# A change to a kernel

A Trainium2 kernel in Tile. Each change is traced through the code before it is run; then its result is given, and at the end why.

## The inputs

From the reference program:

~~~python
D_MODEL = 1024
BATCH = 1
SEQ = 256
DEPTH = 2
D_FF = 2816
EPS = 1e-6
FOURIER_GROUPS = 8
FOURIER_GROUP_DIM = 128
FOURIER_WIDTH = FOURIER_GROUPS * FOURIER_GROUP_DIM
DIL_PAIRS = ((128, 1), (512, 4), (2048, 16))
DIL_HEADS_PER_GROUP = 2
DIL_HEAD_DIM = 64
DIL_HEADS = DIL_HEADS_PER_GROUP * len(DIL_PAIRS)
DIL_WIDTH = DIL_HEADS * DIL_HEAD_DIM
DIL_OUT_WIDTH = DIL_HEADS_PER_GROUP * DIL_HEAD_DIM
DIFF_HEADS = 4
DIFF_HEAD_DIM = 64
DIFF_QK_WIDTH = DIFF_HEADS * 2 * DIFF_HEAD_DIM
DIFF_V_DIM = 2 * DIFF_HEAD_DIM
DIFF_V_WIDTH = DIFF_HEADS * DIFF_V_DIM
SUBLN_EPS = 1e-5
Q_BLOCK = 128
IN_WIDTH = FOURIER_WIDTH + 3 * DIL_WIDTH + 2 * DIFF_QK_WIDTH + DIFF_V_WIDTH
N_BRANCHES = 3
NUM_BUCKETS = 32
MAX_DISTANCE = 1024
N_BIAS_HEADS = DIL_HEADS + DIFF_HEADS
NEG_INF = -1e30
DEPTH_2 = 1
MOBA_HEADS = 8
MOBA_HEAD_DIM = 128
MOBA_WIDTH = MOBA_HEADS * MOBA_HEAD_DIM
MOBA_BLOCK = 256
MOBA_TOPK = 3
MOBA_QCHUNK = 32
ROPE_DIM = MOBA_HEAD_DIM // 4
ROPE_THETA = 500000.0
def setup_inputs(seed=0):
    out = dict(first_inputs(seed))
    for name, value in second_inputs(seed + 1).items():
        if name != "x":
            out[name + "_2"] = value
    return out
def setup_inputs(seed=0):
    import zlib
    import numpy as np
    out = dict(_drawn_inputs(seed))
    spreads = {}
    factors = {}
    for name, (base, spread) in spreads.items():
        noise = np.random.default_rng([zlib.crc32(name.encode()), seed]).standard_normal(out[name].shape)
        drawn = base * np.exp(spread * noise) if base else spread * noise
        out[name] = jnp.asarray(drawn.astype(out[name].dtype))
    for name, factor in factors.items():
        out[name] = (out[name] * factor).astype(out[name].dtype)
    return out
~~~

## The kernel

This version passes the check below. Parts that the changes do not touch are left out, as marked.

~~~python
import math
import numpy as np
import concourse.bacc as bacc
import concourse.bass as bass
import concourse.tile as tile
from concourse import mybir
from concourse.bass_utils import run_bass_kernel_spmd
FT = mybir.dt.float32
FR = mybir.dt.float32r
I32 = mybir.dt.int32
AF = mybir.ActivationFunctionType
OP = mybir.AluOpType
AX = mybir.AxisListType
PSUM = bass.MemoryType.PSUM
S, D, L = 256, 1024, 2
DFF = 2816
# ... lines 17 to 22 stand in the diff
    return [(w, k, c0, c1) for k in range(lo, hi)]
def first_interleaved(w, blocks):
    return [ks(w, 4 * h, 4 * h + 4, a, b) for h in range(2) for a, b in blocks]
def ffn_chunks(g, u, d):
    out = []
    for j in range(6):
        a, b = 512 * j, min(512 * j + 512, DFF)
        if j == 0:
            out += [ks(w, 4 * h, 4 * h + 4, a, b) for h in range(2) for w in (g, u)]
        elif j < 5:
            out += [ks(w, 4 * h, 4 * h + 4, a, b) for w in (g, u) for h in range(2)]
        else:
# ... lines 35 to 43 left out
def mixer_chunks(l):
# ... lines 45 to 51 left out
    out.append([(b, 0, 0, 512), (b, 0, 512, 1024)])
# ... lines 53 to 55 left out
def second_chunks():
# ... lines 57 to 61 left out
    out.append(ks(w, 0, 8, 6144, 6272))
# ... lines 63 to 77 left out
def constants():
    f = np.float32
    c = {}
    c["ident"] = np.eye(128, dtype=f)
# ... lines 82 to 119 left out
    c["fold"] = np.concatenate([np.eye(64, dtype=f)] * 2)
    c["before"] = (s < t).astype(f)
    c["slots"] = np.ascontiguousarray(np.broadcast_to(np.arange(SL, dtype=f), (128, SL)))
# ... lines 123 to 126 left out
def layout(a):
    o = {}
    parts = []
    for ch in dense_chunks():
        rows = [a[w][l][128 * k:128 * k + 128, c0:c1] for (w, l), k, c0, c1 in ch]
        parts.append(np.concatenate(rows, 1).ravel())
    o["dense"] = np.concatenate(parts)
    o["ada"] = np.ascontiguousarray(a["w_ada_2"][0].reshape(8, 128, 6, 1024).transpose(2, 0, 1, 3))
# ... lines 135 to 142 left out
    o["exp_bias_out"] = np.ascontiguousarray(a["b_exp_out_2"][0])
    o["x"] = np.ascontiguousarray(a["x"][0].reshape(2, 128, D).transpose(1, 0, 2))
# ... lines 145 to 158 left out
    o["router"] = np.ascontiguousarray(a["w_router_2"][0].reshape(8, 128, NE).transpose(1, 0, 2))
    o["b_router"] = np.ascontiguousarray(a["b_router_2"][0])
    o["final_norm"] = np.ascontiguousarray(a["final_norm_w_2"])
    o.update(constants())
    return {"d_" + k: v for k, v in o.items()}
def build(tc, I, out, tap=None, stop=None, start=None):
    nc = tc.nc
    I = {k[2:]: v for k, v in I.items()}
    V, A, T, G, SP = nc.vector, nc.scalar, nc.tensor, nc.gpsimd, nc.sync
# ... lines 168 to 176 left out
    def bcast_row(ap, n, off=0):
        return bass.AP(tensor=ap.tensor, offset=ap.offset + off, ap=[[0, 128], [1, n]])
    def rep(ap, n, axis):
        dims = [list(d) for d in ap.ap]
        dims.insert(axis, [0, n])
        return bass.AP(tensor=ap.tensor, offset=ap.offset, ap=dims)
    opened = {}
    def enter(name, bufs, **kw):
        p = pool(name, bufs, **kw)
        opened[name] = p
        return p.__enter__()
    def leave(*names):
        for n in names:
            opened.pop(n).__exit__(None, None, None)
    con = enter("con", 1)
# ... lines 192 to 195 left out
    x = con.tile([128, 2, D], FT, name="x")
    for t in range(2):
        SP.dma_start(x[:, t], I["x"][:, t])
    ident = const("ident", I["ident"], [128, 128])
    gains = const("gains", I["gains"], [128, 6, 8])
    ones = con.tile([128, 128], FT, name="ones")
    V.memset(ones, 1.0)
    mhalf = con.tile([128, 8], FT, name="mhalf")
    V.memset(mhalf, -0.5)
    table = tc.dram_tile([10, 512], FT, name="table")
    tables = tc.dram_tile([128, 5120], FT, name="tables")
    poswgt = tc.dram_tile([2, 128, 2, NE], FT, name="poswgt")
    mods = tc.dram_tile([4, D], FT, name="mods")
    class Stream:
        def __init__(self, chunks, raw, hl, names, ahead=2):
            self.ch, self.raw, self.hl = chunks, raw, hl
            self.nraw, self.ahead = names, ahead
# ... lines 213 to 223 stand in the diff
        def convert(self):
            i = self.c
            r, w = self.R.pop(i), self.ch[i][1]
            h = self.hl.tile([128, 2048], FR, name="wh")
            lo = self.hl.tile([128, 2048], FR, name="wl")
            A.activation(h[:, :w], r[:, :w], AF.Copy)
            V.tensor_tensor(lo[:, :w], r[:, :w], h[:, :w], OP.subtract)
# ... lines 231 to 242 stand in the diff
            return self.C.pop(self.u - 1)
    def split(hi, lo, src, scale=None):
        if scale is None:
            A.activation(hi, src, AF.Copy)
            V.tensor_tensor(lo, src, hi, OP.subtract)
        else:
            A.activation(hi, src, AF.Copy, scale=scale)
            V.scalar_tensor_tensor(lo, src, scale, hi, op0=OP.mult, op1=OP.subtract)
    def prod(ps, xh, xl, wh, wl, start, stop_):
        T.matmul(ps, lhsT=xh, rhs=wh, start=start, stop=False)
        T.matmul(ps, lhsT=xh, rhs=wl, start=False, stop=False)
        T.matmul(ps, lhsT=xl, rhs=wh, start=False, stop=stop_)
    def mm_tok(ps, X, W, pieces, w, last, mid=None):
        xh, xl = X
        wh, wl = W
        for t in range(2):
            if t == 1 and mid:
                mid()
            for k, o in pieces:
                sl = slice(128 * t, 128 * t + 128)
                prod(ps[t][:, :w], xh[:, k, sl], xl[:, k, sl], wh[:, o:o + w], wl[:, o:o + w],
                     k == 0, k == last)
    def rms_power(o, ss, scale, eps):
        V.tensor_scalar(o, ss, scale, eps, op0=OP.mult, op1=OP.add)
        n = o.shape[-1]
        G.tensor_tensor(o, o, mhalf[:, :n], op=OP.pow)
    try:
        dense = []
        off = 0
        for ch in dense_chunks():
            w = width(ch)
            dense.append((bass.AP(tensor=I["dense"].tensor, offset=I["dense"].offset + off, ap=[[w, 128], [1, w]]), w))
            off += 128 * w
        for e in range(NE + 1):
            for j in range(4):
                if e < NE:
                    dense += [(I["exp_in"][e, j, h], 2048) for h in range(2)]
                if e:
                    dense.append((I["exp_out"][e - 1, j // 2, j % 2], 2048))
        raw = enter("raw", RAW)
# ... lines 283 to 291 stand in the diff
        psT = enter("psT", 2, space=PSUM)
        def bank(name="mm"):
            return psA.tile([128, 512], FT, name=name, tag="mm")
        def tbank(name="tp"):
            return psT.tile([128, 512], FT, name=name, tag="tp")
        def two(tile_, k):
            return tile_[:, k:k + 2].rearrange("p a b -> p (a b)")
        def chunk4(h, w=512):
            return [(4 * h + i, w * i) for i in range(4)]
        ada = {"cols": con.tile([128, 2, 8], FT, name="ada_cols")}
        def side_steps():
# ... lines 303 to 315 left out
            V.tensor_tensor(dm, p[:10, :], dm, OP.add)
# ... lines 317 to 321 left out
            def load(i):
                if i < 96:
                    s, k = divmod(i, 8)
                    tiles[i] = adp.tile([128, 512], FT, name="ada_w")
                    SP.dma_start(tiles[i], I["ada"][s // 2, k][:, 512 * (s % 2):512 * (s % 2) + 512])
            load(0)
            load(1)
            for s in range(12):
                acc = ad1.tile([128, 512], FT, name="ada_acc")
                for k in range(8):
                    w = tiles.pop(8 * s + k)
                    if k == 0:
                        V.tensor_scalar(acc, w, c[:, 0:1], None, op0=OP.mult)
                    else:
                        V.scalar_tensor_tensor(acc, w, c[:, k:k + 1], acc, op0=OP.mult, op1=OP.add)
# ... lines 337 to 339 left out
                if s < 4:
# ... lines 341 to 344 left out
                    V.tensor_tensor(ada["cols"][:, s // 2, sl], p[:, :4], bc[:, s // 2, sl], OP.add)
                else:
# ... lines 347 to 350 left out
                    V.tensor_tensor(row, p[0:1, :], row, OP.add)
                    G.dma_start(mods[s // 2 - 2:s // 2 - 1, sl], row)
                yield
        def new_xt():
            return (xtp.tile([128, 8, S], FR, name="xth"), xtp.tile([128, 8, S], FR, name="xtl"))
        def turned(src, k, n=2):
            p = tbank()
            for i in range(n):
                for t in range(2):
                    T.transpose(p[:, 256 * i + 128 * t:256 * i + 128 * t + 128],
                                src[:, t, 128 * (k + i):128 * (k + i) + 128], ident)
            return p
        def make_xt(X, src, half, gcol=None):
            for k in (4 * half, 4 * half + 2):
                p = turned(src, k)
                if gcol is None:
                    split(two(X[0], k), two(X[1], k), p)
                else:
                    for i in range(2):
                        split(X[0][:, k + i], X[1][:, k + i], p[:, 256 * i:256 * i + 256],
# ... lines 371 to 376 left out
        def rms_of(ss, eps, name="rstd", pre=None):
            r = sm.tile([128, 2], FT, name=name)
            V.tensor_tensor(r, ss[:, 0:2], ss[:, 2:4], OP.add)
            if pre is not None:
                for _ in range(2):
                    V.tensor_tensor(r, r, pre, OP.mult)
            rms_power(r, r, 1.0 / D, eps)
            return r
        class Norm:
            def __init__(self, gcol):
                self.g = gcol
                self.X = new_xt()
                self.ss = sm.tile([128, 4], FT, name="ss")
            def half(self, h):
                make_xt(self.X, x, h, self.g)
# ... lines 392 to 394 left out
        def ffn(norm, next_gain):
            X = norm.X
            with pool("ffn", 1) as fp, pool("ffw", 2) as fw:
                hT = (fp.tile([128, 22, S], FR, name="hth"), fp.tile([128, 22, S], FR, name="htl"))
                pend = None
                def turn(j, w, h):
                    for c in range(0, w // 128, 2):
                        p = turned(h, c)
                        split(two(hT[0], 4 * j + c), two(hT[1], 4 * j + c), p)
                for j in range(6):
# ... lines 405 to 407 left out
                    def silu():
                        for t in range(2):
                            A.activation(s[:, t, :w], pg[t][:, :w], AF.Silu, scale=norm.r[:, t:t + 1])
                    def step(ps, lo, n):
                        mm_tok(ps, X, get(), [(lo + i, w * i) for i in range(n)], w, 7)
                    if j == 0:
                        step(pg, 0, 4)
                        norm.half(1)
                        pu = [bank("u") for _ in range(2)]
                        step(pu, 0, 4)
                        step(pg, 4, 4)
                        silu()
                        step(pu, 4, 4)
                    elif j < 5:
                        step(pg, 0, 4)
                        turn(*pend)
                        step(pg, 4, 4)
                        silu()
                        pu = [bank("u") for _ in range(2)]
                        step(pu, 0, 4)
                        step(pu, 4, 4)
                    else:
                        step(pg, 0, 8)
                        turn(*pend)
                        silu()
                        pu = [bank("u") for _ in range(2)]
                        step(pu, 0, 8)
# ... lines 435 to 441 left out
                for c in range(11):
                    W = get()
                    part = tiles[4 * c:4 * c + 4]
                    for n in range(2):
# ... lines 446 to 451 left out
                        if pcs[-1][0] == 21:
                            sl = slice(512 * n, 512 * n + 512)
                            for t in range(2):
                                V.scalar_tensor_tensor(x[:, t, sl], ps[t], 0.5, x[:, t, sl],
                                                       op0=OP.mult, op1=OP.add)
                    if c == 0:
                        turn(*pend)
# ... lines 459 to 461 left out
        class Steps:
            def __init__(self, units):
                self.units, self.live = list(units), []
            def step(self):
                if self.units:
                    self.live.append(self.units.pop(0))
                for u in list(self.live):
                    if next(u, "end") == "end":
                        self.live.remove(u)
                return bool(self.units or self.live)
        def mixer(l, norm, next_gain):
            X = norm.X
            lam_init = 0.8 - 0.6 * math.exp(-0.3 * l)
            mp = enter("mx", 1)
# ... lines 476 to 485 left out
            sg = mp.tile([128, 1], FT, name="subln")
            G.dma_start(sg, I["subln"][:, l])
            fo = enter("fourier", 1)
            fw = enter("fouw", 2)
# ... lines 490 to 493 left out
            ds_ = (fo.tile([128, 2, 256], FR, name="dsh"), fo.tile([128, 2, 256], FR, name="dsl"))
            dc_ = (fo.tile([128, 256], FR, name="dch"), fo.tile([128, 256], FR, name="dcl"))
            ain = (fo.tile([128, 2, D], FR, name="ah"), fo.tile([128, 2, D], FR, name="al"))
            def after_first():
                norm.half(1)
                dg = sm.tile([128, 2, 128], FT, name="diag")
                for t in range(2):
                    V.tensor_scalar(dg[:, t], ident, norm.r[:, t:t + 1], None, op0=OP.mult)
# ... lines 502 to 544 left out
            for g in range(0, 14, 2):
                W = get()
# ... lines 547 to 566 left out
            zb = enter("zb", 2)
# ... lines 568 to 581 left out
            def dil_unit(s, qt):
# ... lines 583 to 585 left out
                lo = aw.tile([128, 3, 256], FT, name="dlog", tag="lo")
# ... lines 587 to 605 left out
                po = bank("dpv")
# ... lines 607 to 612 left out
            def diff_unit(h, qt):
# ... lines 614 to 619 left out
                lo = aw.tile([128, 2, 256], FT, name="flog", tag="lo")
# ... lines 621 to 641 left out
                po = bank("fpv")
# ... lines 643 to 739 left out
        def second_mixer():
            p2 = enter("p2", 1)
# ... lines 742 to 751 left out
            xg = s0.tile([128, 2, D], FT, name="xg", tag="oa")
            ss = s0.tile([128, 4], FT, name="ssx")
            sg = s0.tile([128, 4], FT, name="ssg")
# ... lines 755 to 764 left out
            X = new_xt()
# ... lines 766 to 803 left out
            def turn():
                if pend:
                    nat, dst, n = pend.pop(0)
                    for c in (0, 2):
                        p = turned(nat, c)
                        A.activation(two(dst, 4 * n + c), p, AF.Copy)
# ... lines 810 to 824 left out
            for dst in (kT, mv):
                for n in range(2):
# ... lines 827 to 833 left out
                    else:
                        for t in range(2):
                            A.activation(mv[:, t, 512 * n:512 * n + 512], ps[t], AF.Copy)
            turn()
            tap("mqT", qT)
            mw = enter("mobaw", 2)
            sc = 128 ** -0.5
            def moba_unit(h):
# ... lines 842 to 845 left out
                V.tensor_tensor(e[:, 0:128], p[:, 0:128], causal, OP.add)
                V.tensor_copy(e[:, 128:256], p[:, 128:256])
                V.tensor_tensor(e[:, 256:384], p[:, 256:384], causal, OP.add)
                f = mw.tile([128, 8], FT, name="mf")
                V.tensor_reduce(f[:, 0:1], e[:, 0:128], axis=AX.X, op=OP.max, negate=True)
                V.tensor_reduce(f[:, 1:2], e[:, 128:384], axis=AX.X, op=OP.max, negate=True)
                V.tensor_scalar(f[:, 0:2], f[:, 0:2], sc, None, op0=OP.mult)
                A.activation(e[:, 0:128], e[:, 0:128], AF.Exp, scale=sc, bias=f[:, 0:1], accum_out=f[:, 2:3])
                A.activation(e[:, 128:384], e[:, 128:384], AF.Exp, scale=sc, bias=f[:, 1:2], accum_out=f[:, 3:4])
# ... lines 855 to 857 left out
                for i in range(3):
                    T.transpose(pt[:, 128 * i:128 * i + 128], e[:, 128 * i:128 * i + 128], ident)
                pT = mw.tile([128, 3, 128], FT, name="mpT")
                A.activation(pT.rearrange("p a b -> p (a b)"), pt[:, :384], AF.Copy)
                yield
                po = bank("mpv")
                hs = slice(128 * h, 128 * h + 128)
                T.matmul(po[:, 0:128], lhsT=pT[:, 0], rhs=mv[:, 0, hs], start=True, stop=True)
                for i in range(2):
                    T.matmul(po[:, 128:256], lhsT=pT[:, 1 + i], rhs=mv[:, i, hs], start=i == 0, stop=i == 1)
                for t in range(2):
                    V.tensor_scalar(oa[:, t, hs], po[:, 128 * t:128 * t + 128], f[:, 4 + t:5 + t], None, op0=OP.mult)
            att = Steps([moba_unit(h) for h in range(8)])
            QK = p2.tile([128, 4, 2, S], FT, name="gqk", tag="r0")
            gv = p2.tile([128, 2, D], FT, name="gv", tag="r1")
            lg = (p2.tile([128, 2, 512], FR, name="lgh"), p2.tile([128, 2, 512], FR, name="lgl"))
            gmask = p2.tile([128, 7, 128], I32, name="gmask")
            G.dma_start(gmask, I["gla_mask"])
            gwt = p2.tile([17, 512], FT, name="gwt")
            G.dma_start(gwt, I["gla_gate"])
            gl = p2.tile([17, S], FT, name="gl")
            V.memset(gl, 1.0)
            for g in range(0, 8, 2):
                W = get()
                p = bank("gqk")
                for i in range(2):
                    for k in range(8):
                        o = 1024 * i + 128 * k
                        prod(p[:, 256 * i:256 * i + 256], W[0][:, o:o + 128], W[1][:, o:o + 128],
                             X[0][:, k], X[1][:, k], k == 0, k == 7)
                att.step()
                hh = g % 4
                A.activation(QK[:, hh:hh + 2, 1 if g < 4 else 0], p.rearrange("p (a b) -> p a b", a=2), AF.Copy,
                             scale=sc if g < 4 else 1.0)
            W = get()
            p = bank("glow")
            for k in range(8):
                prod(p[:, :S], W[0][:, 128 * k:128 * k + 128], W[1][:, 128 * k:128 * k + 128],
                     X[0][:, k], X[1][:, k], k == 0, k == 7)
            V.tensor_copy(gl[0:16], p[0:16, :S])
            att.step()
            lsw = enter("lsw", 1)
            for t in range(2):
# ... lines 901 to 905 left out
                V.scalar_tensor_tensor(ab, mn, 2.0, pz, op0=OP.mult, op1=OP.subtract)
                A.activation(ab, ab, AF.Exp)
                A.activation(ab, ab, AF.Ln, bias=1.0)
                V.tensor_tensor(mn, mn, ab, OP.subtract)
                split(lg[0][:, t], lg[1][:, t], mn, 1.0 / 16)
            leave("lsw")
            for n in range(2):
                ps = [bank("gv") for _ in range(2)]
                for h in range(2):
                    mm_tok(ps, X, get(), chunk4(h), 512, 7)
                    att.step()
                for t in range(2):
                    A.activation(gv[:, t, 512 * n:512 * n + 512], ps[t], AF.Copy)
            while att.step():
                pass
            tap("oa", oa)
            oaT = (p2.tile([128, 8, S], FR, name="oah"), p2.tile([128, 8, S], FR, name="oal"))
            for h in range(2):
                make_xt(oaT, oa, h)
            leave("mobaw", "moban", "moba")
            GP = enter("gla", 1)
            gw = enter("glaw", 2)
            ob = GP.tile([128, 2, D], FT, name="ob")
            gr = GP.tile([128, 2, D], FT, name="gr")
            z = GP.tile([128, 2, 2 * D], FT, name="z2")
            obs = GP.tile([128, 8], FT, name="obs")
            nw = GP.tile([128, 256], FT, name="gnw")
            G.dma_start(nw, bcast_row(I["gla_norm"], 256))
            cross = {}
            def gla_unit(h, t):
# ... lines 936 to 961 left out
                if t == 1:
                    px = tbank()
                    T.matmul(px[:, 0:128], lhsT=cross[h], rhs=E[:, 7], start=True, stop=True)
                    A.activation(Sc[:, 1], px[:, 0:128], AF.Copy)
                V.tensor_tensor(Sc[:, 0], p[0][:, 0:128], ident, OP.mult)
# ... lines 967 to 971 left out
                po = bank("go")
                T.matmul(po[:, :256], lhsT=Sc[:, 0], rhs=gv[:, t, vs], start=True, stop=t == 0)
                if t == 1:
                    T.matmul(po[:, :256], lhsT=Sc[:, 1], rhs=gv[:, 0, vs], start=False, stop=True)
                A.activation(ob[:, t, vs], po[:, :256], AF.Copy)
# ... lines 977 to 979 left out
            zb = enter("zb", 2)
            for j in range(6):
                ps = [bank("z") for _ in range(2)]
                for h in range(2):
                    mm_tok(ps, X, get(), chunk4(h), 512, 7)
                    att.step()
                if j < 2:
                    for t in range(2):
                        A.activation(gr[:, t, 512 * j:512 * j + 512], ps[t], AF.Copy)
                else:
                    bg = zb.tile([128, 512], FT, name="bg")
                    G.dma_start(bg, bcast_row(I["b_merge"], 512, 512 * (j - 2)))
                    for t in range(2):
                        V.tensor_tensor(z[:, t, 512 * j - 1024:512 * j - 512], ps[t], bg, OP.add)
            while att.step():
# ... lines 995 to 1004 left out
            for i in (0, 2, 1, 3):
                A.activation(z[:, :, 512 * i:512 * i + 512], z[:, :, 512 * i:512 * i + 512], AF.Sigmoid)
            obT = (p2.tile([128, 8, S], FR, name="obh", tag="r0"), p2.tile([128, 8, S], FR, name="obl", tag="r1"))
            M = new_xt()
            m = gr
            def gated(ps, i, n, first):
                for t in range(2):
# ... lines 1012 to 1015 left out
                    else:
                        V.tensor_tensor(zz, ps[t], zz, OP.mult)
                        V.tensor_tensor(mm, mm, zz, OP.add)
            g1 = p2.tile([128, D], FT, name="gate1", tag="gex")
            G.dma_start(g1, bcast_row(mods, D))
            for n in range(2):
                for b, src in enumerate((oaT, obT)):
                    ps = [bank("y") for _ in range(2)]
                    for h in range(2):
                        mm_tok(ps, src, get(), chunk4(h), 512, 7)
# ... lines 1026 to 1029 left out
                    gated(ps, 2 * b + n, n, b == 0)
            ps = [[bank("o") for _ in range(2)] for _ in range(2)]
            ss = sm.tile([128, 4], FT, name="ss")
            for h in range(2):
                for n in range(2):
                    mm_tok(ps[n], M, get(), chunk4(h), 512, 7)
                    if h == 0 and n == 0:
                        make_xt(M, m, 1)
                    if h == 1:
                        sl = slice(512 * n, 512 * n + 512)
                        for t in range(2):
                            V.tensor_tensor(z[:, t, sl], ps[n][t], g1[:, sl], OP.mult)
# ... lines 1042 to 1048 stand in the diff
            w2 = enter("ew2", 2)
            slots = ep.tile([128, SL], FT, name="slots")
            G.dma_start(slots, I["slots"])
            before = ep.tile([128, 128], FT, name="before")
            G.dma_start(before, I["before"])
            fold = ep.tile([128, SL], FT, name="fold")
            G.dma_start(fold, I["fold"])
            ebias = ep.tile([128, NE, 16], FT, name="ebias")
            G.dma_start(ebias, I["exp_bias"])
            h2 = (ep.tile([128, 2, D], FR, name="h2h"), ep.tile([128, 2, D], FR, name="h2l"))
# ... lines 1059 to 1071 stand in the diff
            B2 = rp.tile([128, D], FT, name="B2")
# ... lines 1073 to 1078 stand in the diff
            G.dma_start(br, bcast_row(I["b_router"], NE))
            V.scalar_tensor_tensor(A2, A2, 1.0, n2, op0=OP.add, op1=OP.mult)
            hn = rp.tile([128, 2, D], FT, name="hn")
            hT = rp.tile([128, 8, S], FT, name="h2T")
            for t in range(2):
                V.scalar_tensor_tensor(hn[:, t], x[:, t], r[:, t:t + 1], A2, op0=OP.mult, op1=OP.mult)
                V.tensor_tensor(hn[:, t], hn[:, t], B2, OP.add)
            for k in range(0, 8, 2):
                p = turned(hn, k)
                A.activation(two(hT, k), p, AF.Copy)
            for t in range(2):
                split(h2[0][:, t], h2[1][:, t], hn[:, t])
            lgt = rp.tile([128, 2, NE], FT, name="lgt")
# ... lines 1092 to 1096 left out
            V.tensor_tensor(lgt, p[:, :2 * NE].rearrange("p (a b) -> p a b", a=2), rep(br, 2, 1), OP.add)
            sel = rp.tile([128, 2, NE], FT, name="sel")
            m8 = rp.tile([128, 2, 8], FT, name="m8")
            nm = rp.tile([128, 2], FT, name="nm")
            den = rp.tile([128, 4], FT, name="den")
# ... lines 1102 to 1111 left out
            V.tensor_reduce(den[:, 0:2], wgt, axis=AX.X, op=OP.add)
            V.reciprocal(den[:, 2:4], den[:, 0:2])
            V.tensor_tensor(wgt, wgt, rep(den[:, 2:4], NE, 2), OP.mult)
# ... lines 1115 to 1119 left out
            T.matmul(p[:, 2 * NE:3 * NE], lhsT=ones, rhs=sel[:, 1], start=False, stop=True)
            V.scalar_tensor_tensor(pos, p[:, :2 * NE].rearrange("p (a b) -> p a b", a=2), 1.0, sel,
                                   op0=OP.add, op1=OP.mult)
            V.tensor_scalar(pos, pos, -1.0, None, op0=OP.add)
            V.tensor_reduce(den[0:1, 0:1], p[0:1, 2 * NE:3 * NE], axis=AX.X, op=OP.max)
            V.tensor_copy(most[:, 0:1], den[0:1, 0:1])
            p = tbank()
            for t in range(2):
                T.transpose(p[:NE, 128 * t:128 * t + 128], wgt[:, t], ident)
            V.tensor_copy(wT.rearrange("p a b -> p (a b)"), p[:NE, :256])
            tap("logits", lgt)
            tap("wgt", wgt)
# ... lines 1132 to 1138 stand in the diff
            pfp = enter("psF", 1, space=PSUM)
            def hbank(name):
                return php.tile([128, 512], FT, name=name, tag="h")
            y = [[ypp.tile([128, 512], FT, name=f"y{t}{n}") for n in range(2)] for t in range(2)]
# ... lines 1143 to 1149 stand in the diff
                    self.oh = w2.tile([128, 2, 256], FR, name="oh")
                    self.x = xgp.tile([128, 8, 4, 2, SL], FR, name="xgt")
                    self.w = w2.tile([128, 4, 2, 128], FT, name="ohw")
                    self.todo = [lambda k=k: self.gather(k) for k in range(8)] + \
                                [lambda e=e: self.weights(e) for e in (0, 2)]
                    for t in range(2):
                        V.tensor_tensor(self.oh[:, t].rearrange("p (a b) -> p a b", a=4),
                                        rep(pos[:, t, 4 * g:4 * g + 4], SL, 2), rep(slots, 4, 1), OP.is_equal)
                def gather(self, k):
                    p = hbank("gat")
                    for i in range(2):
# ... lines 1161 to 1192 stand in the diff
                                           skip_runtime_bounds_check_because="a count of at most S tokens")
                if e < NE:
# ... lines 1195 to 1253 stand in the diff
                    sl = slice(512 * n, 512 * n + 512)
                    V.tensor_tensor(ys[:, t, sl], y[t][n], g2[:, sl], OP.mult)
            leave("psF", "psO", "psH", "psY")
            fp = enter("rest", 2)
            f1 = enter("rest1", 1)
            pp = enter("psR", 2, space=PSUM)
            with tc.If(count > SL):
                with tc.For_i(0, NE, 1) as e:
                    rest(e, fp, f1, pp, h2, slots, ys, g2)
            leave("psR", "rest1", "rest")
            return ys, fn
        def rest(e, fp, f1, pp, h2, slots, ys, g2):
# ... lines 1266 to 1278 left out
            for b in range(1, S // SL):
                ohf = f1.tile([128, 2, SL], FT, name="rohf")
                oh = f1.tile([128, 2, SL], FR, name="roh")
                pt = bk("rt")
                for t in range(2):
                    V.tensor_scalar(ohf[:, t], slots, float(SL * b), pw[:, 0, t:t + 1], op0=OP.add, op1=OP.is_equal)
                    V.tensor_copy(oh[:, t], ohf[:, t])
                    V.tensor_scalar(ohf[:, t], ohf[:, t], pw[:, 1, t:t + 1], None, op0=OP.mult)
                    T.transpose(pt[:SL, 128 * t:128 * t + 128], ohf[:, t], ident)
                wt = f1.tile([SL, 2, 128], FT, name="rwt")
                V.tensor_copy(wt.rearrange("p a b -> p (a b)"), pt[:SL, :256])
                xg = f1.tile([128, 8, SL], FT, name="rxg")
                for k in range(8):
                    p = bk("rx")
                    for i in range(2):
                        for t in range(2):
                            T.matmul(p[:, :SL], lhsT=h2[i][:, t, 128 * k:128 * k + 128], rhs=oh[:, t],
                                     start=i + t == 0, stop=i + t == 2)
                    V.tensor_copy(xg[:, k], p[:, :SL])
                ac = f1.tile([128, 8, SL], FT, name="rac")
                hs = f1.tile([SL, 2, 512], FT, name="rhs")
                for j in range(4):
                    p = bk("rh")
                    for h in range(2):
                        w = weights(I["exp_in"][one, j, h])
                        for i in range(4):
                            k = 4 * h + i
                            T.matmul(p[:SL, :], lhsT=xg[:, k], rhs=w[:, 512 * i:512 * i + 512], start=k == 0, stop=k == 7)
                    V.tensor_copy(hs[:, j % 2], p[:SL, :])
                    if j % 2 == 0:
                        continue
                    hf = j // 2
                    pf = bk("rf")
                    for jj in range(2):
                        for c in range(4):
                            o = 4 * (c // 2) + 2 * jj + c % 2
                            T.transpose(pf[:, SL * o:SL * o + SL], hs[:, jj, 128 * c:128 * c + 128], ident[:SL, :SL])
                    v = f1.tile([128, 8, SL], FT, name="rv")
                    V.tensor_tensor(v, pf.rearrange("p (a b) -> p a b", a=8), rep(eb[:, 8 * hf:8 * hf + 8], SL, 2), OP.add)
                    V.tensor_scalar(v, v, 7.0, None, op0=OP.min)
                    sg = f1.tile([128, 4, SL], FT, name="rsg")
                    A.activation(sg, v[:, 0:4], AF.Sigmoid, scale=1.702)
                    V.tensor_scalar(v[:, 4:8], v[:, 4:8], -7.0, 1.0, op0=OP.max, op1=OP.add)
                    V.tensor_tensor(v[:, 4:8], v[:, 4:8], v[:, 0:4], OP.mult)
                    V.tensor_tensor(ac[:, 4 * hf:4 * hf + 4], v[:, 4:8], sg, OP.mult)
                for n in range(2):
                    p = bk("ro")
                    for h in range(2):
                        w = weights(I["exp_out"][one, n, h])
                        for i in range(4):
                            k = 4 * h + i
                            T.matmul(p[:SL, :], lhsT=ac[:, k], rhs=w[:, 512 * i:512 * i + 512], start=k == 0, stop=k == 7)
                    os_ = f1.tile([SL, 512], FT, name="ros")
                    V.tensor_copy(os_, p[:SL, :])
                    sl = slice(512 * n, 512 * n + 512)
                    for t in range(2):
# ... lines 1335 to 1337 left out
                        V.tensor_tensor(d, p, g2[:, sl], OP.mult)
                        V.tensor_tensor(ys[:, t, sl], ys[:, t, sl], d, OP.add)
        def finish(ys, fn):
            ss = sm.tile([128, 4], FT, name="ss")
            for t in range(2):
                V.tensor_tensor(x[:, t], x[:, t], ys[:, t], OP.add)
            for n in range(2):
                sumsq(ss, x, n)
            r = rms_of(ss, 1e-5)
            for t in range(2):
                V.scalar_tensor_tensor(ys[:, t], x[:, t], r[:, t:t + 1], fn, op0=OP.mult, op1=OP.mult)
                SP.dma_start(out[:, t], ys[:, t])
        with tc.manual_schedule():
          try:
              if start == "moe":
                  st.d = st.c = st.u = SECOND
# ... lines 1354 to 1360 stand in the diff
                  r = rms_of(ss, 1e-5)
                  ys, fn = moe(r)
                  finish(ys, fn)
                  raise Stop
              if start == "second":
                  st.d = st.c = st.u = SECOND
                  st.skip = SECOND
                  for _ in side_steps():
                      pass
                  leave("ada1", "ada")
                  r = second_mixer()
                  tap("x2b", x)
                  at("x2b")
                  ys, fn = moe(r)
                  finish(ys, fn)
# ... lines 1376 to 1378 left out
              st.hook = lambda: next(side, None)
# ... lines 1380 to 1392 left out
              leave("ada1", "ada")
# ... lines 1394 to 1396 left out
              ys, fn = moe(r)
              finish(ys, fn)
# ... lines 1399 to 1402 left out
    for n in reversed(list(opened)):
        leave(n)
def kernel(**inputs):
    arrays = layout({k: np.asarray(v) for k, v in inputs.items()})
    nc = bacc.Bacc("TRN2", target_bir_lowering=False, num_devices=1)
    I = {k: nc.dram_tensor(k, v.shape, mybir.dt.from_np(v.dtype), kind="ExternalInput").ap() for k, v in arrays.items()}
    out = nc.dram_tensor("out", (128, 2, D), FT, kind="ExternalOutput").ap()
# ... lines 1410 to 1412 left out
    return np.ascontiguousarray(r.results[0]["out"].transpose(1, 0, 2)).reshape(1, S, D)
~~~

## The check

Each version is built for the chip and then run in the instruction-level simulator with its race detector on. The run must end, and the outputs must be finite and agree with the reference within bounds. A version can fail by a data race, a semaphore race, a deadlock, NaN or inf, wrong values, a read of memory that it has not written, or a refusal by the build. The simulator fills memory that was never written with NaN and refuses most reads of bytes that still belong to an earlier tile. Tile gives a tile its slot at its first write; tiles of one tag take their slots in the order in which the code first writes them, while other ready work may be reordered; a deadlock over slots is found when the kernel is built.

## Change 1, to the kernel above

~~~diff
--- before.py
+++ after.py
@@ -17,6 +17,7 @@
 NE, SL = 32, 64
 NEG = -1e30
 RAW = 2
+MORE = 4
 SECOND = 0
 GLA_LEVELS = [1, 2, 4, 8, 16, 32, 64]
 def ks(w, lo, hi, c0, c1):
@@ -213,11 +214,16 @@
             self.d = self.c = self.u = 0
             self.R, self.C = {}, {}
             self.hook = None
+            self.more = None
+            self.pre, self.post, self.step = [], [], 0
             self.skip = 0
         def load(self):
             if self.d < len(self.ch):
                 ap, w = self.ch[self.d]
-                r = self.raw.tile([128, 2048], FT, name="raw")
+                p = self.raw
+                if self.more:
+                    p = self.more[self.d % (len(self.more))]
+                r = p.tile([128, 2048], FT, name="raw")
                 SP.dma_start(r[:, :w], ap)
                 self.R[self.d] = r
                 self.d += 1
@@ -231,12 +237,22 @@
             self.C[i] = (h, lo)
             self.c += 1
             self.load()
+        def due(self, q):
+            now = [f for n, f in q if n <= self.step]
+            q[:] = [(n, f) for n, f in q if n > self.step]
+            for f in now:
+                f()
+        def later(self, q, n, f):
+            q.append((self.step + n, f))
         def get(self):
             if self.u == self.skip:
                 while self.d < min(self.skip + self.nraw, len(self.ch)):
                     self.load()
+            self.step += 1
+            self.due(self.pre)
             while self.c <= min(self.u + self.ahead, len(self.ch) - 1):
                 self.convert()
+            self.due(self.post)
             if self.hook:
                 self.hook()
             self.u += 1
@@ -283,9 +299,9 @@
         hl = enter("hl", 3)
         st = Stream(dense, raw, hl, RAW)
         get = st.get
-        xtp = enter("xt", 1)
         sm = enter("small", 2)
         jk = enter("junk", 1)
+        xtp = enter("xt", 1)
         adp = enter("ada", 2)
         ad1 = enter("ada1", 1)
         psA = enter("psA", 6, space=PSUM)
@@ -1042,7 +1058,7 @@
                             V.tensor_tensor(x[:, t, sl], x[:, t, sl], z[:, t, sl], OP.add)
                         sumsq(ss, x, n)
             r = rms_of(ss, 1e-5)
-            leave("zb", "glaw", "gla", "p2")
+            leave("zb", "glaw", "gla", "p2", "xt")
             return r
         def moe(r):
             ep = enter("ep", 1)
@@ -1059,13 +1075,9 @@
             wgt = ep.tile([128, 2, NE], FT, name="wgt")
             pos = ep.tile([128, 2, NE], FT, name="pos")
             wT = ep.tile([NE, 2, 128], FT, name="wgtT")
-            bo = ep.tile([NE, D], FT, name="bo")
-            G.dma_start(bo, I["exp_bias_out"])
             most = ep.tile([1, 2], I32, name="most")
-            g2 = ep.tile([128, D], FT, name="gate2")
-            G.dma_start(g2, bcast_row(mods, D, 3 * D))
-            fn = ep.tile([128, D], FT, name="fnorm")
-            G.dma_start(fn, bcast_row(I["final_norm"], D))
+            raw2 = enter("raw2", MORE)
+            st.more = [raw2] * MORE + [raw] * RAW
             rp = enter("router", 1)
             A2 = rp.tile([128, D], FT, name="A2")
             G.dma_start(A2, bcast_row(mods, D, 2 * D))
@@ -1073,6 +1085,8 @@
             G.dma_start(B2, bcast_row(mods, D, D))
             n2 = rp.tile([128, D], FT, name="n2")
             G.dma_start(n2, bcast_row(I["norm2"], D))
+            bo = rp.tile([NE, D], FT, name="bo")
+            G.dma_start(bo, I["exp_bias_out"])
             wr = rp.tile([128, 8, NE], FT, name="wr")
             G.dma_start(wr, I["router"])
             br = rp.tile([128, NE], FT, name="br")
@@ -1132,7 +1146,7 @@
             tap("pos", pos)
             G.dma_start(poswgt[0], pos)
             G.dma_start(poswgt[1], wgt)
-            leave("router", "psT", "psA")
+            leave("psT", "psA")
             ypp = enter("psY", 1, space=PSUM)
             php = enter("psH", 2, space=PSUM)
             pop = enter("psO", 1, space=PSUM)
@@ -1143,7 +1157,9 @@
             for t in range(2):
                 for n in range(2):
                     T.matmul(y[t][n], lhsT=wT[:, t], rhs=bo[:, 512 * n:512 * n + 512], start=True, stop=False)
+            leave("router")
             xgp = enter("xg", 2)
+            PRE, POST, later = st.pre, st.post, st.later
             class Group:
                 def __init__(self, g):
                     self.g = g
@@ -1161,32 +1177,95 @@
                         for t in range(2):
                             T.matmul(p[:, 256 * i:256 * i + 256], lhsT=h2[i][:, t, 128 * k:128 * k + 128],
                                      rhs=self.oh[:, t], start=t == 0, stop=t == 1)
-                    A.activation(self.x[:, k].rearrange("p e c s -> p c e s"),
-                                 p.rearrange("p (c e s) -> p c e s", c=2, e=4), AF.Copy)
+                    later(PRE, 1, lambda: A.activation(self.x[:, k].rearrange("p e c s -> p c e s"),
+                                                       p.rearrange("p (c e s) -> p c e s", c=2, e=4), AF.Copy))
                 def weights(self, e):
-                    p = hbank("wts")
+                    ds_ = []
                     for t in range(2):
                         d = w2.tile([128, 2, 2, SL], FT, name="wdup")
                         oh = self.oh[:, t].rearrange("p (a b) -> p a b", a=4)[:, e:e + 2]
                         wg = rep(wgt[:, t, 4 * self.g + e:4 * self.g + e + 2], SL, 2)
                         for c in range(2):
                             V.tensor_tensor(d[:, :, c], oh, wg, OP.mult)
-                        for i in range(2):
-                            T.transpose(p[:, 256 * i + 128 * t:256 * i + 128 * t + 128],
-                                        d[:, i].rearrange("p a b -> p (a b)"), ident)
-                    V.tensor_copy(self.w[:, e:e + 2].rearrange("p a b c -> p (a b c)"), p)
+                        ds_.append(d)
+                    def turn():
+                        p = hbank("wts")
+                        for t in range(2):
+                            for i in range(2):
+                                T.transpose(p[:, 256 * i + 128 * t:256 * i + 128 * t + 128],
+                                            ds_[t][:, i].rearrange("p a b -> p (a b)"), ident)
+                        later(PRE, 1, lambda: A.activation(self.w[:, e:e + 2].rearrange("p a b c -> p (a b c)"), p,
+                                                           AF.Copy))
+                    later(POST, 1, turn)
                 def step(self):
                     if self.todo:
                         self.todo.pop(0)()
+            def flush():
+                while PRE or POST:
+                    st.step += 1
+                    st.due(PRE)
+                    st.due(POST)
             G0 = Group(0)
             while G0.todo:
                 G0.step()
+                if len(G0.todo) % 2 == 0:
+                    flush()
             grp = {0: G0}
             act, osb = {}, {}
             def combine(e, n):
                 g = grp[e // 4]
                 for t in range(2):
-                    T.matmul(y[t][n], lhsT=g.w[:, e % 4, t], rhs=osb[e][:, n], start=False, stop=e == NE - 1)
+                    T.matmul(y[t][n], lhsT=g.w[:, e % 4, t], rhs=osb[e, n], start=False, stop=e == NE - 1)
+            def hidden(e, j):
+                X = grp[e // 4].x
+                ph = hbank("hid")
+                for h in range(2):
+                    wh, wl = get()
+                    for i in range(4):
+                        k = 4 * h + i
+                        lhs = X[:, k, e % 4].rearrange("p c s -> p (c s)")
+                        T.matmul(ph, lhsT=lhs, rhs=wh[:, 512 * i:512 * i + 512], start=k == 0, stop=False)
+                        T.matmul(ph, lhsT=lhs, rhs=wl[:, 512 * i:512 * i + 512], start=False, stop=k == 7)
+                hs = w2.tile([128, 512], FT, name="hs")
+                later(PRE, 1, lambda: A.activation(hs, ph, AF.Copy))
+                later(POST, 2, lambda: folded(e, j, hs))
+            pfs = {}
+            def folded(e, j, hs):
+                if j % 2 == 0:
+                    pfs[0] = pfp.tile([128, 8, SL], FT, name="pf")
+                pf = pfs[0]
+                for c in range(4):
+                    T.matmul(pf[:, 4 * (c // 2) + 2 * (j % 2) + c % 2], lhsT=hs[:, 128 * c:128 * c + 128], rhs=fold,
+                             start=True, stop=True)
+                if j % 2 == 0:
+                    return
+                hf = j // 2
+                v = w2.tile([128, 8, SL], FT, name="v")
+                V.tensor_tensor(v, pf, rep(ebias[:, e, 8 * hf:8 * hf + 8], SL, 2), OP.add)
+                V.tensor_scalar(v, v, 7.0, None, op0=OP.min)
+                V.tensor_scalar(v[:, 4:8], v[:, 4:8], -7.0, 1.0, op0=OP.max, op1=OP.add)
+                V.tensor_tensor(v[:, 4:8], v[:, 4:8], v[:, 0:4], OP.mult)
+                sg = w2.tile([128, 4, SL], FT, name="sg")
+                hi, lo = (act[e][:, 4 * hf:4 * hf + 4, i] for i in range(2))
+                later(PRE, 1, lambda: A.activation(sg, v[:, 0:4], AF.Sigmoid, scale=1.702))
+                later(POST, 1, lambda: V.tensor_tensor(v[:, 4:8], v[:, 4:8], sg, OP.mult))
+                later(PRE, 2, lambda: A.activation(hi, v[:, 4:8], AF.Copy))
+                later(POST, 2, lambda: V.tensor_tensor(lo, v[:, 4:8], hi, OP.subtract))
+            pos_ = {}
+            def outputs(e, j):
+                n, kh = divmod(j, 2)
+                if kh == 0:
+                    pos_[0] = pop.tile([128, 512], FT, name="po")
+                po = pos_[0]
+                wh, wl = get()
+                for i in range(4):
+                    lhs = act[e][:, 4 * kh + i].rearrange("p c s -> p (c s)")
+                    T.matmul(po, lhsT=lhs, rhs=wh[:, 512 * i:512 * i + 512], start=kh + i == 0, stop=False)
+                    T.matmul(po, lhsT=lhs, rhs=wl[:, 512 * i:512 * i + 512], start=False, stop=kh == 1 and i == 3)
+                if kh:
+                    osb[e, n] = w2.tile([128, 512], FT, name="osb")
+                    later(PRE, 1, lambda: A.activation(osb[e, n], po, AF.Copy))
+                    later(POST, 2, lambda: combine(e, n))
             for e in range(NE + 1):
                 if e == 3:
                     count = nc.values_load(most[:, 0:1], min_val=0, max_val=S,
@@ -1195,59 +1274,21 @@
                     act[e] = w2.tile([128, 8, 2, SL], FR, name="act")
                 for j in range(4):
                     if e < NE:
-                        X = grp[e // 4].x
-                        ph = hbank("hid")
-                        for h in range(2):
-                            wh, wl = get()
-                            for i in range(4):
-                                k = 4 * h + i
-                                lhs = X[:, k, e % 4].rearrange("p c s -> p (c s)")
-                                T.matmul(ph, lhsT=lhs, rhs=wh[:, 512 * i:512 * i + 512], start=k == 0, stop=False)
-                                T.matmul(ph, lhsT=lhs, rhs=wl[:, 512 * i:512 * i + 512], start=False, stop=k == 7)
-                        hs = w2.tile([128, 512], FT, name="hs")
-                        A.activation(hs, ph, AF.Copy)
+                        hidden(e, j)
                     if e:
-                        n, kh = divmod(j, 2)
-                        if j == 0:
-                            osb[e - 1] = w2.tile([128, 2, 512], FT, name="osb")
-                        if kh == 0:
-                            po = pop.tile([128, 512], FT, name="po")
-                        wh, wl = get()
-                        for i in range(4):
-                            lhs = act[e - 1][:, 4 * kh + i].rearrange("p c s -> p (c s)")
-                            T.matmul(po, lhsT=lhs, rhs=wh[:, 512 * i:512 * i + 512], start=kh + i == 0, stop=False)
-                            T.matmul(po, lhsT=lhs, rhs=wl[:, 512 * i:512 * i + 512], start=False, stop=kh == 1 and i == 3)
-                        if kh:
-                            A.activation(osb[e - 1][:, n], po, AF.Copy)
-                    if e < NE:
-                        if j % 2 == 0:
-                            pf = pfp.tile([128, 8, SL], FT, name="pf")
-                        for c in range(4):
-                            T.matmul(pf[:, 4 * (c // 2) + 2 * (j % 2) + c % 2], lhsT=hs[:, 128 * c:128 * c + 128], rhs=fold,
-                                     start=True, stop=True)
-                        if j % 2:
-                            hf = j // 2
-                            v = w2.tile([128, 8, SL], FT, name="v")
-                            V.tensor_tensor(v, pf, rep(ebias[:, e, 8 * hf:8 * hf + 8], SL, 2), OP.add)
-                            V.tensor_scalar(v, v, 7.0, None, op0=OP.min)
-                            sg = w2.tile([128, 4, SL], FT, name="sg")
-                            A.activation(sg, v[:, 0:4], AF.Sigmoid, scale=1.702)
-                            V.tensor_scalar(v[:, 4:8], v[:, 4:8], -7.0, 1.0, op0=OP.max, op1=OP.add)
-                            V.tensor_tensor(v[:, 4:8], v[:, 4:8], v[:, 0:4], OP.mult)
-                            V.tensor_tensor(v[:, 4:8], v[:, 4:8], sg, OP.mult)
-                            split(act[e][:, 4 * hf:4 * hf + 4, 0], act[e][:, 4 * hf:4 * hf + 4, 1], v[:, 4:8])
-                    if e and j == 3:
-                        combine(e - 1, 0)
-                    if e > 1 and j == 0:
-                        combine(e - 2, 1)
-                    if e < NE and e % 4 >= 1:
-                        if e % 4 == 1 and j == 0 and e // 4 + 1 < NE // 4:
-                            grp[e // 4 + 1] = Group(e // 4 + 1)
-                        if e // 4 + 1 in grp:
-                            grp[e // 4 + 1].step()
-            combine(NE - 1, 1)
-            leave("xg")
+                        outputs(e - 1, j)
+                    g = e // 4 + 1
+                    if e < NE and e % 4 >= 1 and g < NE // 4:
+                        if e % 4 == 1 and j == 0:
+                            grp[g] = Group(g)
+                        grp[g].step()
+            flush()
+            leave("xg", "raw2", "ew2")
             yp = enter("yout", 1)
+            g2 = yp.tile([128, D], FT, name="gate2")
+            G.dma_start(g2, bcast_row(mods, D, 3 * D))
+            fn = yp.tile([128, D], FT, name="fnorm")
+            G.dma_start(fn, bcast_row(I["final_norm"], D))
             ys = yp.tile([128, 2, D], FT, name="ys")
             for n in range(2):
                 for t in range(2):
@@ -1354,7 +1395,7 @@
                   st.skip = SECOND
                   for _ in side_steps():
                       pass
-                  leave("ada1", "ada")
+                  leave("ada1", "ada", "xt")
                   ss = sm.tile([128, 4], FT, name="ss")
                   for n in range(2):
                       sumsq(ss, x, n)
~~~

### Trace

1. Hunks in order.
- `MORE = 4`: constant.
- `Stream`: `more`, `pre`, `post`, `step`; `load` picks a pool by `self.d % len(self.more)`; `get` raises `step`, drains `pre`, converts, drains `post`.
- `xt` opens after `small` and `junk`, and closes at the end of `second_mixer` or in the `moe` start.
- `moe`: `raw2` (4 slots of 8 KiB) opens; `bo` moves to `router`; `g2` and `fn` move to `yout`; `router` closes after the `bo` matmuls.
- `Group.gather` and `Group.weights` defer evacuations and transposes; `flush` is new.
- `folded` and `combine` become delayed steps, as do the evacuations in `hidden` and `outputs`; `osb` is one tile per (e, n).
- The loop loses the inline activation block and the explicit `combine` calls; a final `flush()`; `ew2` and `raw2` close earlier.

2. Pool nesting. Could closing order be broken? SBUF order is `raw, hl, small, junk, xt, ada, ada1`; `ada1, ada` close, then `p2...` and `xt`. Later `ep, ew2, raw2, router` open; `router` closes, `xg` opens, then `xg, raw2, ew2` close. That is last in, first out. PSUM closes `psT, psA`, the reverse of their opening, and opens four others; SBUF and PSUM are separate memories. `bo` is read by the matmuls just before `leave("router")`. `g2` is loaded before `V.tensor_tensor(ys..., g2...)`. All names have a writer.

3. Stream slots. `load` is still called once per `convert`, so in code order two raw tiles are loaded and not yet converted. With d % 6 in 0..3 a tile comes from `raw2`, with 4 and 5 from `raw`. Two outstanding tiles never exceed either pool's slots, and each is read by a convert emitted before the slot returns. `convert` reaches u+2 with three `hl` slots; chunk u-1's matmuls are already emitted, since the deferred functions use no `wh` or `wl`. This closes.

4. Closures. Do lambdas bind late to changed loop variables? Each lies in a function call of its own, with `k`, `e`, `j`, `p`, `ph`, `hs`, `po` as locals. `hi, lo = (act[e][...] ...)` is unpacked at once. `due` computes `now` and cuts `q` in place before calling, so new entries survive, and `PRE` and `POST` stay the same lists. No fault here.

5. `hbank`, two slots. Take e = 5, j = 0, with `hidden`'s second get at step s. Its evacuation is in PRE s+1, `outputs` runs at s+1, then `gather` takes a bank, evacuated in PRE s+2. The next `hidden` first writes after get s+2. For a `weights` step, `turn` takes a bank at POST s+2 and is evacuated at PRE s+3, so `hid` plus `wts` make two. This fits.

6. `wdup`, two slots, in G0's start. `todo` has 10 items and `flush` runs when the remaining length is even. After the gathers, `weights(0)` leaves length 1 with no flush, then `weights(2)` writes its two `d` tiles before the first `turn` is emitted. Is that a cycle? The third `d` write on VectorE waits for the first `turn`'s transposes. Those need only the first two `d` tiles and a bank, and on TensorE they sit ahead of the second `turn`. So VectorE waits while TensorE goes on, and no wait leads back to the third write, provided other ready work is allowed to proceed. If the builder insisted on one total order it would be a slot deadlock; what `manual_schedule` enforces is not printed, so this remains a possibility and not a finding.

7. `pf`, one slot: first write at `folded(e, even)`, last read by VectorE at `folded(e, odd)`, next tile two `folded` calls on. `hs`: written PRE s+1, read POST s+2; for e = 0 the next is written at s+3. `osb`: written PRE +1, read at POST +2. `po`: evacuated at PRE +1, the next `po` being written after that get or later. These close.

8. Is each half of `act[e]` written before `outputs` reads it? Let `hidden(e, 3)`'s second get be step s. `later(POST, 2, lambda: folded(e, j, hs))` runs at POST s+2. Inside, sigmoid is at PRE s+3, the product at POST s+3, `hi` at PRE s+4, `lo` at POST s+4. These fill `act[e][:, 4:8]`.
- First trip, e = 0: each `hidden` takes two gets, so s = 8 for j = 3 and `lo` is emitted at POST 12. Reads: `hidden(1, 0)` uses 9 and 10, `outputs(0, 0)` uses 11 and reads rows 0..3, written by POST 8. `hidden(1, 1)` uses 12 and 13, `outputs(0, 1)` uses 14 and reads rows 4..7. Good.
- Middle trip, e = 10: `outputs(9, 3)` uses s+1, `hidden(11, 0)` s+2 and s+3, `outputs(10, 0)` s+4, `hidden(11, 1)` s+5 and s+6, `outputs(10, 1)` s+7. The write at s+4 is earlier. Good.
- Last trip, e = 31: `outputs(30, 3)` uses s+1. Then e = 32 = NE, `if e < NE: hidden(e, j)` is skipped, and each j makes one get. `outputs(31, 0)` uses s+2, whose POST runs `folded(31, 3)`. `outputs(31, 1)` uses s+3, which emits only sigmoid and product. Its matmuls, with kh = 1, take `act[e][:, 4 * kh + i]`, rows 4..7 of `act[31]`. `hi` comes at PRE s+4, in the get of `outputs(31, 2)`.

9. Does anything close that gap? `flush()` stands after the whole loop; the e = 32 body has none. The dependence tracker sees a read emitted before its writer, so the later `hi` and `lo` writes are ordered after the matmuls, not before. `act[31]` already holds its slot through rows 0..3, written from `folded(31, 1)`. Rows 4..7 of that slot still carry bytes of `act[29]`, since `act` has two slots in `w2`. TensorE therefore reads another tile's bytes on every schedule. The printed lines decide this.

10. Remaining places. `outputs(31, 3)` at s+5 comes after the `lo` write, so n = 1 is right; the last `combine` falls in the final `flush()`, and `stop=e == NE - 1` is met for both n. Evacuations on ScalarE go from PSUM to SBUF in fp32 (`self.x` in float32r), which is legal. `count` still reads `most`, which stays in `ep`. The SBUF total cannot be formed because several pool widths are left out.

11. Weighing. The certain fault is the tail: in the shortened trip e = NE the delay of four gets after `hidden` outlasts the get of `outputs(31, 1)`, which reads the unwritten half of `act[31]`. The simulator should refuse that read as bytes of an earlier tile. The `wdup` order at G0 is a lesser risk of a build-time deadlock, and space is a lesser one again.

Verdict before the run: it reads memory that it has not written, or goes out of bounds (chance of passing: 4 in 100).

### Result

The version read memory that it had not written, or went out of bounds.

~~~text
RuntimeError: Attempt to read data for sbuf tensor act_19947 (id: 2849) accessed memory that's potentially conflicting with
  - act_19489 (line 1274, 
~~~

## Trying a fix

Steps 8 and 9 found this: `act_19947` (id 2849) matches `act[31]`, whose rows 4..7 are unwritten, and `act_19489` matches `act[29]`, allocated at line 1274. The message is cut there. Draining the queues before the hidden-free trip supplies those writes.

~~~diff
--- before.py
+++ after.py
@@ -1273,4 +1273,6 @@
                 if e < NE:
                     act[e] = w2.tile([128, 8, 2, SL], FR, name="act")
+                if e == NE:
+                    flush()
                 for j in range(4):
                     if e < NE:
~~~

At e = 32 `flush()` emits the last `osb[30, 1]` evacuation, `folded(31, 3)`, the sigmoid, product, `hi` and `lo`, then `outputs(31, 0)`. Both halves of `act[31]` are then written before any read. No tile or slot is added, and `combine(30, 1)` still precedes `combine(31, 1)`. The `wdup` order evidently got past the build. A fault in the tail, in `rest` or in the numbers could still have been hidden, which is the smaller risk. Chance of passing: 88 in 100.

The patched version passed the check.

The run confirms the cause: draining both queues at e = 32 emits the writes of `act[31]` before `outputs(31, 1)` reads them. The patched version was not run on a chip. The patch cures the fault. It gives up the interleaving of expert 31's delayed steps with `outputs(31, 0)`, which reads rows 0..3 alone. That the two names are `act[31]` and `act[29]` is an inference, since the message names no expert. By the printed code, a `flush()` just before `outputs(31, 1)` would also emit the writes in time and would leave `outputs(31, 0)` interleaved; that was not run.

## Why change 1 failed

The rule is the checker's: it refuses most reads of bytes that still belong to an earlier tile, and the one in `outputs(31, 1)` is such a read. The order comes from the code: a delay counted in gets holds only while enough gets follow. In the older kernel the inline `split(act[e]...)` stood before the next trip. A chip would be harmed: the matmuls would take stale activations for expert 31 (not run).

The trace in hindsight. The trace's forecast was right. Step 8 decided it by running the last trip with e = 32, and step 9 added that nothing drained the queues in between. Step 6 left one doubt, `weights(2)` writing its `wdup` tiles before the first `turn` is emitted; the failing version was built and reached the simulator, and the patched version keeps that order, so the feared slot deadlock did not occur. Steps 6 and 10 rested partly on unprinted matter, the behaviour of `manual_schedule` and the left-out pool widths; the build accepted both.

To carry over. When a change delays work by a count of loop calls, recount the delay in the final trip where some calls are skipped, and check that every delayed write is emitted before its first read there.
